# A change to a kernel

A Trainium2 kernel in raw Bass. Each change is traced through the code before it is run; then its result is given, and at the end why.

## The inputs

From the reference program:

~~~python
D_MODEL = 2048
BATCH = 1
SEQ = 256
DEPTH = 1
ATTN_HEAD_DIM = 64
D_ATTN = D_MODEL // 2
N_ATTN_HEADS = D_ATTN // ATTN_HEAD_DIM
ROT_DIM = ATTN_HEAD_DIM // 4
ROPE_THETA = 500000.0
DILATED_PATTERNS = ((128, 1), (512, 4), (2048, 16))
ATTN_BLOCK = 128
SSM_HEAD_DIM = 64
D_SSM = D_MODEL // 2
N_SSM_HEADS = D_SSM // SSM_HEAD_DIM
SSM_GROUPS = 4
SSM_STATE = 128
CONV_WIDTH = 4
SSD_CHUNK = 128
D_CONV = D_SSM + 2 * SSM_GROUPS * SSM_STATE
DT_MIN = 1e-3
DT_MAX = 1e-1
D_MIX = D_ATTN + D_SSM
D_IN = 3 * D_ATTN + D_SSM + D_CONV + N_SSM_HEADS
N_MEM = 256
N_CROSS_HEADS = 4
CROSS_HEAD_DIM = 128
D_CROSS = N_CROSS_HEADS * CROSS_HEAD_DIM
D_FF = 4 * D_MODEL
EPS = 1e-6
PLE_DIM = 256
RMS_EPS = 1e-6
N_HEADS = 16
QK_NOPE_DIM = 128
QK_ROPE_DIM = 64
V_HEAD_DIM = 128
QK_HEAD_DIM = QK_NOPE_DIM + QK_ROPE_DIM
Q_LORA_RANK = 768
KV_LORA_RANK = 512
ROPE_THETA_2 = 10000.0
Q_BLOCK = 128
D_RNN = D_MODEL
RNN_BLOCKS = 16
RNN_BLOCK_DIM = D_RNN // RNN_BLOCKS
LRU_C = 8.0
def setup_inputs(seed=0):
    out = dict(first_inputs(seed))
    for name, value in second_inputs(seed + 1).items():
        if name != "x":
            out[name + "_2"] = value
    return out
def setup_inputs(seed=0):
    import zlib
    import numpy as np
    out = dict(_drawn_inputs(seed))
    spreads = {}
    factors = {'g_q': 4.307,
     'g_k': 3.848,
     'g_attn_out': 3.756,
     'conv_b': 3.072,
     'g_ssm_out': 4.007,
     'g_cross': 8.0,
     'g_mem': 8.0,
     'g_cq': 8.0,
     'g_ck': 8.0,
     'g_mlp': 2.855,
     'b_gate_2': 62.296,
     'q_norm_2': 8.0,
     'kv_norm_2': 5.996,
     'conv_b_2': 41.584,
     'b_rg_a_2': 200.0,
     'b_rg_x_2': 64.0,
     'ple_norm_2': 200.0,
     'w_rg_a_2': 64.0,
     'w_rg_x_2': 7.306,
     'lru_lambda_2': 60.336,
     'ffn_norm_2': 8.0,
     'w_peer_q_2': 4.476,
     'peer_subkeys_2': 4.473,
     'peer_u_2': 4.93,
     'peer_v_2': 4.438,
     'p_2': 6.385,
     'w_ple_gate_2': 8.0,
     'w_ple_proj_2': 6.396}
    for name, (base, spread) in spreads.items():
        noise = np.random.default_rng([zlib.crc32(name.encode()), seed]).standard_normal(out[name].shape)
        drawn = base * np.exp(spread * noise) if base else spread * noise
        out[name] = jnp.asarray(drawn.astype(out[name].dtype))
    for name, factor in factors.items():
        out[name] = (out[name] * factor).astype(out[name].dtype)
    return out
~~~

## The kernel

This version passes the check below. Parts that the changes do not touch are left out, as marked.

~~~python
from contextlib import ExitStack
import numpy as np
import concourse.bass as bass
from concourse import mybir
F32 = mybir.dt.float32
U32 = mybir.dt.uint32
I32 = mybir.dt.int32
R32 = mybir.dt.float32r
ALU = mybir.AluOpType
ACT = mybir.ActivationFunctionType
AXX = mybir.AxisListType.X
NEG = -1e30
EPS = 1e-6
T = 256
UNIT = 1024
NRAW = 3
NPAIR = 5
CONSTS = [("ident", 128), ("ones", 128), ("rot2", 128), ("triu", 128), ("sel1", 7), ("mask", 384),
          ("iota", 16), ("invf", 8), ("eps", 1), ("eps128", 1), ("minus_half", 1)]
VECS = [("g_mix", 16), ("g_cross", 16), ("g_mem", 16), ("g_mlp", 16), ("attn_norm", 16), ("ffn_norm", 16),
# ... lines 21 to 25 left out
LAYERS = [("w_ck", 4, 8, 128, 2, False), ("w_cv", 4, 4, 256, 4, True), ("w_v", 8, 4, 256, 4, True),
          ("w_qk", 16, 4, 256, 4, True), ("w_dt", 1, 8, 128, 2, False), ("w_xbc", 16, 8, 128, 2, False),
          ("w_z", 8, 8, 128, 2, False), ("w_out", 16, 8, 128, 2, False), ("w_cq", 4, 8, 128, 2, False),
          ("w_co", 16, 4, 256, 1, False), ("w_up0", 32, 8, 128, 2, False), ("w_down0", 16, 8, 128, 4, False),
          ("w_up1", 32, 8, 128, 2, False), ("w_down1", 16, 8, 128, 4, False), ("w2_low", 11, 8, 128, 2, False),
          ("w2_xr", 16, 8, 128, 2, False), ("w2_yr", 16, 8, 128, 2, False), ("w2_gr", 16, 8, 128, 2, False),
          ("w2_ga", 16, 8, 128, 2, False), ("w2_rnn_o", 16, 8, 128, 2, False), ("w2_uq", 24, 6, 128, 1, False),
# ... lines 33 to 38 stand in the diff
    for name, n in items:
        out[name] = (at, n)
        at += n
    return out, at
class Layer:
# ... lines 44 to 49 stand in the diff
        self.order = [(b, p) for b in range(self.blocks) for p in range(self.parts)]
        if self.name in LATE:
            self.order[:6] = [(b, p) for p in range(2) for b in range(3)]
    def after(self, unit, j):
        return self.done0 + (unit - self.unit0) * self.per + j + 1
    def done(self, c):
        b, j = divmod(c, self.per)
        return self.after(self.unit0 + self.order.index((b, self.parts - 1)), j)
# ... lines 58 to 76 left out
SQ = counted([("mem", 2), ("ssm3", 1), ("g_mlp", 16), ("q_norm", 2), ("kv_norm", 1), ("ple_norm", 8)])
# ... lines 78 to 80 left out
NORM = counted([("mem", 1), ("g_mix", 1), ("attn", 1), ("ssm0", 1), ("ssm1", 1), ("ssm2", 1), ("ssm3", 1), ("g_cross", 1), ("g_mlp", 1), ("attn_norm", 1),
# ... lines 82 to 86 left out
RXN = {"mem": 1, "g_mix": 2, "g_cross": 3, "g_mlp": 4, "attn_norm": 5, "ffn_norm": 6, "ple_norm": 7}
NORMED = counted([(n, 16) for n in ("g_mix", "g_cross", "g_mlp", "attn_norm", "ffn_norm", "ple_norm")])
CAUSAL = ((0, 128), (128, 256))
class Engine:
    def __init__(self, e, own=None):
        self.e, self.own, self.n, self.met, self.last = e, own, 0, {}, None
    def wait_ge(self, sem, n):
        if n > self.met.get(id(sem), 0):
            self.met[id(sem)] = n
            self.e.wait_ge(sem, n)
    def prev(self):
        if self.last is not None:
            self.wait_ge(*self.last)
    def done(self, ins, sig=None):
        if sig is None:
            self.n += 1
            sig = (self.own, self.n)
        ins.then_inc(sig[0], 1)
        self.last = sig
# ... lines 106 to 108 left out
def drain(g):
    for _ in g:
        pass
# ... lines 112 to 127 left out
def build(nc, A, out):
    ctx = ExitStack()
    with ctx:
        def sb(name, shape, dt=F32):
            return ctx.enter_context(nc.sbuf_tensor(name, shape, dt))
        def sem(name):
            return ctx.enter_context(nc.semaphore(name))
        co, ncon = offsets(CONSTS)
        vo, nvec = offsets(VECS)
        L, NUNITS = stream()
        STREAM = [A[n[:5]][int(n[5:])] if n[:5] in ("w2_uk", "w2_uv") else A[n][b * a.parts + p]
                  for n, a in L.items() for b, p in a.order]
        X = sb("X", [128, 16, T])
        with nc.sbuf_tensor("HF", [128, 2, 16 * T], F32) as HF:
            pass
        HS = sb("HS", [128, 2, 16 * T], R32)
        with nc.sbuf_tensor("BIG", [128, 20480], F32) as BIG:
            pass
        BIGR = sb("BIGR", [128, 20480], R32)
# ... lines 147 to 149 left out
        HL = sb("HL", [128, NPAIR, 2, UNIT], R32)
# ... lines 151 to 156 left out
        TMP = sb("TMP", [128, 2, 1024])
# ... lines 158 to 160 left out
        KEEP = sb("KEEP", [128, 4, T])
# ... lines 162 to 164 left out
        RX, CX = KEEP[:, 2, :], KEEP[:, 3, :]
        PS = [ctx.enter_context(nc.psum_tensor(f"ps{i}", [128, 512], F32)) for i in range(8)]
        norm_bank, tr_bank, out_bank = PS[3][:, :], PS[6][:, :], PS[7][:, :]
        def bank(L, c):
            return PS[(L.chunk0 + c) % 3][:, :]
# ... lines 170 to 181 left out
        def bigr(o, n):
            return BIGR[:, o:o + n * T].rearrange("p (c t) -> p c t", t=T)
        def tmp(i):
            return TMP[:, i, :].rearrange("p (c t) -> p c t", t=T)
        hs = [HS[:, j, :].rearrange("p (c t) -> p c t", t=T) for j in range(2)]
# ... lines 187 to 192 stand in the diff
        pin = [HS[:, 0, 2048:2560].rearrange("p (c t) -> p c t", t=T),
               HS[:, 0, 2560:3072].rearrange("p (c t) -> p c t", t=T)]
        MEM = chunks(16384, 16)
        QT, QK = chunks(0, 8), chunks(0, 16)
        VT = big(4096, 2048).rearrange("p (i d) -> p i d", i=2)
# ... lines 198 to 232 left out
        Q2 = [BIGR[:, o:o + T] for o in (7680, 7936, 10496, 10752)]
        KHI, KLO = bigr(19712, 1)[:, 0, :], bigr(19968, 1)[:, 0, :]
        os_ = [bigr(0, 16), HS[:, :, :].rearrange("p a b -> p (a b)")[:, 2048:6144].rearrange("p (c t) -> p c t", t=T)]
# ... lines 236 to 269 left out
        last = [3, pair[2], pair[3], 4, 0, 1, 2, 3, pair[2], pair[3]]
        NG = len(gathers)
        def buffer(q):
            return q % 4 if q < 16 else early[(q - 16) % 10] if q < NG - 10 else last[q - NG + 10]
# ... lines 274 to 293 left out
        s_hi, s_lo, s_mm = sem("unit_high"), sem("unit_low"), sem("products_done")
        s_bank = [sem(f"bank{i}_evacuated") for i in range(3)]
# ... lines 296 to 299 left out
        s_nhi, s_nlo, s_rx = sem("normed_high"), sem("normed_low"), sem("rstd_ready")
        s_rb = sem("head_rstd_ready")
        s_v, s_a = sem("vector_op"), sem("scalar_op")
# ... lines 303 to 306 left out
        s_acs, s_acshi, s_acslo = sem("decay_sums"), sem("decay_sums_high"), sem("decay_sums_low")
        s_zs, s_conv, s_silu = sem("z_silu"), sem("conv_done"), sem("xbc_silu")
        s_seg, s_segx, s_ssw, s_sst = sem("segments"), sem("segments_exp"), sem("ssd_weights"), sem("ssd_gated")
        s_memhi, s_memlo = sem("mem_high"), sem("mem_low")
        s_half, s_mxa, s_mxs = sem("rms_scaled"), sem("attn_cut"), sem("ssm_cut")
# ... lines 312 to 317 stand in the diff
        s_yhi, s_ys = sem("y_high"), sem("y_cut")
        s_low, s_lowhi, s_lowcut = sem("low_scaled"), sem("low_high"), sem("low_cut")
        s_kr, s_qp = sem("kr_roped"), sem("qp_roped")
        s_ohi, s_mixin, s_mixhi, s_mix = (sem("o_high"), sem("mix_in"), sem("mix_high"),
                                                sem("mix_cut"))
# ... lines 323 to 340 left out
        def sig_bank(L, c):
            g = L.chunk0 + c
            return s_bank[g % 3], g // 3 + 1
# ... lines 344 to 352 left out
        def sync(e):
# ... lines 354 to 359 left out
            for u in range(NRAW, NUNITS):
# ... lines 361 to 363 left out
                if u in (4, 5):
                    for i in (2 * u - 8, 2 * u - 7):
                        e.dma_start(X[:, 4 * i:4 * i + 4, :], A["xT"][:, 4 * i:4 * i + 4, :]).then_inc(s_x[i], 16)
                if u == 6:
                    e.dma_start(POSI, A["positions"]).then_inc(s_pos, 16)
                if u == L["w2_low"].unit0 + 6:
                    e.wait_ge(s_mm, L["w_down1"].end())
# ... lines 371 to 375 left out
                if u == L["w_pq"].unit0 + 4:
                    e.wait_ge(s_mm, L["w2_out"].end())
                    e.dma_start(SK, A["subkeys"]).then_inc(s_sk, 16)
                if u == L["w2_pp"].unit0 + 4:
                    e.wait_ge(s_mm, L["w_pq"].end())
# ... lines 381 to 387 left out
        def gpsimd(e):
            g = Engine(e, s_g)
            def square_sums(name, m, n=16):
                for c in range(0, n, m):
# ... lines 392 to 394 left out
                    for j in range(m):
# ... lines 396 to 399 left out
                        else:
                            g.done(e.tensor_tensor(NSUM[:, :], NSUM[:, :], sq[:, j, :], ALU.add), sig)
            for i in range(8):
# ... lines 403 to 409 left out
                elif i < 4:
                    g.done(e.tensor_tensor(RS[:, 0, :], MEM[:, i, :], MEM[:, i, :], ALU.mult))
                    g.prev()
                    g.done(e.tensor_tensor(NSUM[:, :], NSUM[:, :], RS[:, 0, :], ALU.add))
                else:
                    g.done(e.tensor_tensor(NSUM[:, :], NSUM[:, :], tmp(1)[:, i - 4, :], ALU.add),
# ... lines 416 to 422 left out
            def chunk_sums(name, groups, m):
                for j in range(groups):
                    g.wait_ge(s_psq, PSQ[name] + j + 1)
                    for c in range(m):
                        sig = (s_padd, PSQ[name] + j + 1) if c == m - 1 else None
                        if j + c == 0:
                            continue
                        g.prev()
                        g.done(e.tensor_tensor(NSUM[:, :], tmp(0)[:, 0, :] if (j, c) == (0, 1) else NSUM[:, :], tmp(j)[:, c, :],
                                               ALU.add), sig)
# ... lines 433 to 443 left out
            for q, (table, n, k) in enumerate(gathers):
                i, h = divmod(n, 8)
                slot, count, before = place[q]
# ... lines 447 to 453 left out
                elif slot >= 4:
                    after = pair.index(slot) if slot > 4 else 4
                    e.wait_ge(s_mm, unit_end[L["w2_pp"].unit0 + (after if after < 4 else -1)])
# ... lines 457 to 461 left out
        def tensor(e):
# ... lines 463 to 467 left out
            def mm(o, l, r, start, stop):
                return e.matmul(o, l, r, start=start, stop=stop, skip_group_check=True)
# ... lines 470 to 472 left out
            def bank_done(L, c):
                pe.wait_ge(*sig_bank(L, c))
# ... lines 475 to 477 left out
            def dense(L, src, evac=None, bg=None, norm=None):
                for u in range(L.unit0, L.unit0 + L.units):
                    block, part = L.order[u - L.unit0]
                    pe.wait_ge(s_lo, u + 1)
                    wh, wl = HL[:, u % NPAIR, 0, :], HL[:, u % NPAIR, 1, :]
                    for j in range(L.per):
                        c = block * L.per + j
                        g = L.chunk0 + c
# ... lines 486 to 494 stand in the diff
                                mm(o, xh, wh[:, w], first, False)
                                mm(o, xh, wl[:, w], False, False)
                                p = mm(o, xl, wh[:, w], False, last)
                            else:
                                w = slice(k * L.cw + j * 128, k * L.cw + j * 128 + 128)
                                mm(o, wh[:, w], xh, first, False)
                                mm(o, wh[:, w], xl, False, False)
                                p = mm(o, wl[:, w], xh, False, last)
                        p.then_inc(s_mm, 1)
                        if norm is not None and u == L.unit0:
                            norm()
                        if part == L.parts - 1:
                            if evac is not None:
                                evac(c)
                            have[L.name] = c + 1
                    if L.tokens or u < L.unit0 + L.units - 1:
                        step(bg)
            def normed(name):
                def src(k):
                    pe.wait_ge(s_nlo, NORMED[name] + k + 1)
                    return hs[0][:, k, :], hs[1][:, k, :]
                return src
            def cut_by(x, sem, count):
# ... lines 518 to 523 stand in the diff
                    pe.wait_ge(s_nfree, n)
                pe.wait_ge(s_square, q + 1)
                for k in range(m):
                    p = mm(norm_bank[:, 0:T], con("ones"), sq[:, k, :], first and k == 0, last and k == m - 1)
                p.then_inc(s_sq, 1)
            def norm_end(name, groups=16):
                pe.wait_ge(s_padd, PSQ[name] + groups)
                pe.wait_ge(s_nfree, NORM[name])
                mm(norm_bank[:, 0:T], con("ones"), NSUM[:, :], True, True).then_inc(s_nsum, 1)
# ... lines 533 to 538 left out
            def mem_sum():
                pe.wait_ge(s_con, 16)
                pe.wait_ge(s_padd, PSQ["mem"] + 1)
                mm(norm_bank[:, 0:T], con("ones"), NSUM[:, :], True, False)
                for j in range(2):
                    pe.wait_ge(s_square, SQ["mem"] + j + 1)
                    for k in range(4):
                        p = mm(norm_bank[:, 0:T], con("ones"), tmp(j)[:, k, :], False, j == 1 and k == 3)
                    p.then_inc(s_sq, 1)
            def first():
# ... lines 549 to 556 left out
                columns(RX, RXN["g_mix"], TURN["rx"])
# ... lines 558 to 560 left out
            def head_rstd(nch, k, q):
                score_free(k)
                pe.wait_ge(s_hsquare, q + 1)
                for c in range(nch):
                    p = mm(score_bank(k)[0:nch, 0:T], con("sel1")[:, 3 - c:3 - c + nch], tmp(1)[:, c, :], c == 0, c == nch - 1)
# ... lines 566 to 580 left out
            def softmax_head(name, h, score, P, PT, vl, lo, rows, ahead=2):
# ... lines 582 to 596 left out
                mm(ob[:, 0:T], vl(0), PT[:, 0:T], True, False)
                mm(ob[:, 128:T], vl(1), PT[:, T:T + 128], False, True).then_inc(s_out, 1)
                yield
            def attn(h):
                c, lo = h // 2, 64 * (h % 2)
                def score(b):
                    pe.wait_ge(s_free3, TURN3["qk"] + 2 * (h // 4) + 2)
                    for i, (at, w) in enumerate(CAUSAL):
                        p = mm(b[:, at:at + w], QK[lo:lo + 64, c, i * 128:i * 128 + 128], QK[lo:lo + 64, 8 + c, 0:w],
                               True, True)
                    return p
                if h == 0:
                    bank_done(L["w_v"], 7)
                yield from softmax_head("attn", h, score, AP_[h % 4], APT,
                                        lambda kt: VT[:, kt, h * 64:h * 64 + 64], lo, 64, 3)
            def turned3(src, t):
                pe.wait_ge(s_free3, t)
                for o, x in src:
                    p = tr(o, x)
                p.then_inc(s_turn3, 1)
            def turned(src, t):
                pe.wait_ge(s_tfree, t)
                for j, s in enumerate(src):
# ... lines 620 to 642 left out
            def ssd_head(h):
# ... lines 644 to 659 left out
                mm(score_bank(k)[:, 0:T], sel, ACS_HALVES[1], False, True).then_inc(s_score, 1)
# ... lines 661 to 664 left out
                mm(tr_bank[:, 0:64], BT[:, g * 128:g * 128 + 128], XW, True, True).then_inc(s_turn, 1)
# ... lines 666 to 671 left out
                mm(ob[:, 128:T], PV, ECS[h % 3], False, True).then_inc(s_out, 1)
# ... lines 673 to 752 left out
            def mixers():
                yield from first()
# ... lines 755 to 758 left out
            mem = cut_by(memh, s_memlo, lambda k: k + 1)
# ... lines 760 to 763 left out
            for name in ("w_v", "w_qk", "w_dt", "w_xbc", "w_z"):
                dense(L[name], normed("g_mix"), None, g_bg)
# ... lines 766 to 773 left out
            def ending():
# ... lines 775 to 779 left out
                drain(g_bg)
# ... lines 781 to 784 left out
            drain(g_end)
# ... lines 786 to 788 left out
            def cross(h):
# ... lines 790 to 794 left out
                bank_done(L["w_cv"], 3)
                bank_done(L["w_cq"], h)
                for i in range(2):
                    p = mm(score_bank(k)[:, i * T:i * T + T], CQ[:, h, i * 128:i * 128 + 128], CK[:, h, :], True, True)
# ... lines 799 to 801 left out
                for i in range(2):
                    p = mm(norm_bank[:, 2 * h + i:2 * h + i + 1], tmp(0)[:, h, i * 128:i * 128 + 128], con("ones")[:, 0:1], True,
# ... lines 804 to 816 left out
                for kt in range(2):
                    p = mm(out_bank[:, 0:T], CV[:, kt, h * 128:h * 128 + 128], CPT[:, kt * T:kt * T + T], kt == 0, kt == 1)
# ... lines 819 to 821 left out
            dense(L["w_cq"], normed("g_cross"), evac_cq, g_cr, lambda: norm_end("g_cross"))
            drain(g_cr)
            def mlp_squares():
                yield
                for c in range(16):
                    ones(NORM["g_mlp"], SQ["g_mlp"] + c, sq_slot(c, 1), 1, c == 0, c == 15)
                    if c % 2:
                        yield
# ... lines 830 to 837 stand in the diff
                    while xr[0] < c0 + 4:
                        yield
                    yield
                    for c in range(c0, c0 + 4):
                        k = SCORE["rglru"] + c
# ... lines 843 to 845 left out
                        mm(score_bank(k)[:, 0:T], WRG[:, c * 128:c * 128 + 128], XR[:, c, :], True, True)
                        mm(score_bank(k)[:, T:2 * T], WRG[:, 2048 + c * 128:2048 + c * 128 + 128], XR[:, c, :], True,
# ... lines 848 to 855 left out
            dense(L["w2_xr"], normed("attn_norm"), evac_xr, g_rg)
            dense(L["w2_yr"], normed("attn_norm"), None, g_rg)
            drain(g_rg)
            dense(L["w2_gr"], normed("attn_norm"))
            dense(L["w2_ga"], normed("attn_norm"))
            def rope2(k, buf):
                score_free(k)
                mm(score_bank(k)[:, 0:T], con("rot2"), buf, True, True).then_inc(s_score, 1)
            def low_norms():
                yield from rms_steps("q_norm", 0, [4, 2], 0, 6)
                yield from rms_steps("kv_norm", 0, [4], 0, 4)
                bank_done(L["w2_low"], 10)
                rope2(SCORE["kr"], KR[:, 0, :])
            g_low = low_norms()
            dense(L["w2_rnn_o"], cut_by(ys, s_ys, lambda k: k // 4 + 1), None, g_low)
            drain(g_low)
            dense(L["w2_uq"], cut_by(cqs, s_lowcut, lambda k: (k + 1) // 2 + 1))
            low = cut_by(cks, s_lowcut, lambda k: (k + 1) // 2 + 5)
            def mla(h):
                def score(b):
                    pe.wait_ge(s_qp, h // 2 + 1)
                    pe.wait_ge(s_kr, 1)
                    bank_done(L["w2_uq"], h)
                    bank_done(L[f"w2_uk{h // 2}"], h % 2)
                    for i, (at, w) in enumerate(CAUSAL):
                        mm(b[:, at:at + w], QN[:, h, i * 128:i * 128 + 128], K2[:, h, 0:w], True, False)
                        mm(b[:, at:at + w], Q2[h % 4][:, i * 128:i * 128 + 128], KHI[:, 0:w], False, False)
                        p = mm(b[:, at:at + w], Q2[h % 4][:, i * 128:i * 128 + 128], KLO[:, 0:w], False, True)
                    return p
                def value(kt):
                    bank_done(L[f"w2_uv{h // 2}"], kt)
# ... lines 887 to 889 left out
            for i in range(8):
                dense(L[f"w2_uk{i}"], low)
                bank_done(L["w2_uq"], 16 + i)
# ... lines 893 to 897 left out
            dense(L["w2_ao"], cut_by(os_, s_ofree, lambda k: OUTS["mla"] + k + 1), None, g_ml)
            def rows():
# ... lines 900 to 905 left out
                columns(RX, RXN["ffn_norm"], TURN["ffn"])
                yield
            g_row = rows()
            dense(L["w2_out"], cut_by(mix, s_mix, lambda k: k + 1), None, g_row)
            def scoring():
                for h in range(8):
# ... lines 912 to 915 left out
                    bank_done(L["w_pq"], 2 * h + 1)
                    score_free(k)
                    for i in range(2):
                        for c in (2 * h, 2 * h + 1):
                            o = i * 256 + c % 2 * 128
                            p = mm(score_bank(k)[:, o:o + 128], PQ[:, c % 8, i * 128:i * 128 + 128],
# ... lines 922 to 933 left out
            drain(g_sc)
# ... lines 935 to 994 left out
            mm(norm_bank[:, 0:T], con("ones"), sq_slot(15, 1)[:, 0, :], False, True).then_inc(s_nsum, 1)
        @block.scalar
        def scalar(e):
# ... lines 998 to 1009 left out
            def copy(o, i, sig=None):
                s.prev()
                s.done(e.copy(o, i), sig)
            def bank_done(L, c):
                s.wait_ge(*sig_bank(L, c))
            def high(u):
                if made[0] <= u < NUNITS:
# ... lines 1017 to 1019 left out
                    if u >= NPAIR:
                        s.wait_ge(s_mm, unit_end[u - NPAIR])
                    copy(HL[:, u % NPAIR, 0, 0:n], RAW[:, u % NRAW, 0:n], (s_hi, u + 1))
            def dense(L, evac=None, bg=None):
                for u in range(L.unit0, L.unit0 + L.units):
                    block, part = L.order[u - L.unit0]
                    if L.name != "w2_pp" or u + 4 < L.unit0 + L.units:
                        high(u + 4)
                    if part == L.parts - 1:
                        for c in range(block * L.per, block * L.per + L.per):
                            if evac is not None:
                                evac(c)
                            have[L.name] = c + 1
                    if L.tokens or u < L.unit0 + L.units - 1:
                        step(bg)
# ... lines 1035 to 1054 left out
            def norm_end(name, L=None):
# ... lines 1056 to 1058 left out
                s.wait_ge(s_nlo, NORMED[name] + 16)
# ... lines 1060 to 1071 left out
            def first():
# ... lines 1073 to 1173 left out
            def rms_steps(name, n, src, sizes, j0, r, div, half, halves, hi, sem, war, t0=0):
                sem_sq, q = (s_psq, PSQ[name]) if name in PSQ else (s_square, SQ[name] + j0)
                for j, m in enumerate(sizes):
                    act(tmp((j + t0) % 2)[:, 0:m, :], src[:, 4 * j:4 * j + m, :], ACT.Square, (sem_sq, q + j + 1))
# ... lines 1178 to 1187 left out
                for j, (c, m) in enumerate(rms_groups(hi.shape[1])):
                    s.wait_ge(s_half, half + j + 1)
                    copy(hi[:, c:c + m, :], tmp((j + halves) % 2)[:, 0:m, :], (sem, half + j + 1))
# ... lines 1191 to 1286 left out
            def evac_v(c):
                block, i = divmod(c, 2)
                s.wait_ge(s_mm, L["w_v"].done(c))
                s.wait_ge(s_tfree, TURN["rx"] + 1)
                act(VT[:, i, 256 * block:256 * block + 256], bank(L["w_v"], c)[:, 0:256], ACT.Identity, sig_bank(L["w_v"], c),
                    scale=SM[:, 289 + i:290 + i])
            def evac_z(c):
                if c % 2:
                    bank_done(L["w_z"], c)
                    act(Z[:, c - 1:c + 1, :], Z[:, c - 1:c + 1, :], ACT.Silu, (s_zs, c // 2 + 1))
            def evac_qk(c):
                block, i = divmod(c, 2)
                G, a = divmod(block, 2)
                s.wait_ge(s_mm, L["w_qk"].done(c))
                if G >= 2:
                    s.wait_ge(s_turn3, TURN3["qk"] + 2 * G - 2)
                act(TG[G % 2][:, 512 * i + 256 * a:512 * i + 256 * a + 256], bank(L["w_qk"], c)[:, 0:256], ACT.Identity,
                    sig_bank(L["w_qk"], c), scale=SM[:, 289 + i:290 + i])
            def evac_cv(c):
                block, i = divmod(c, 2)
                s.wait_ge(s_mm, L["w_cv"].done(c))
                s.wait_ge(s_tfree, TURN["mem"] + 1)
                act(CV[:, i, 256 * block:256 * block + 256], bank(L["w_cv"], c)[:, 0:256], ACT.Identity,
                    sig_bank(L["w_cv"], c), scale=SM[:, 291 + i:292 + i])
# ... lines 1311 to 1321 left out
            def ending():
# ... lines 1323 to 1327 left out
                drain(g_bg)
                yield
                s.wait_ge(s_mxs, 8)
                bank_done(L["w_ck"], 3)
# ... lines 1332 to 1334 left out
            drain(g_end)
# ... lines 1336 to 1339 left out
            def cross(h):
# ... lines 1341 to 1343 left out
                bank_done(L["w_cq"], h)
# ... lines 1345 to 1356 left out
                copy(CPT, tr_bank, (s_tfree, t + 1))
                yield
                s.wait_ge(s_out, OUTS["cross"] + h + 1)
                copy(cx[0][:, h, :], out_bank[:, 0:T], (s_cxhi, h + 1))
# ... lines 1361 to 1366 left out
            drain(g_cr)
            dense(L["w_co"], residual("g_mlp", L["w_co"]))
            norm_end("g_mlp", L["w_up0"])
            s.wait_ge(s_mm, L["w_co"].end())
            for half in range(2):
# ... lines 1372 to 1377 stand in the diff
                dense(up, evac_up)
                if half:
                    s.wait_ge(s_hid, 64)
                dense(L[f"w_down{half}"], residual("attn_norm", L["w_down1"]) if half else None)
            norm_end("attn_norm", L["w2_low"])
            s.wait_ge(s_lin, 2)
# ... lines 1384 to 1415 left out
            def y_high(n):
                s.wait_ge(s_ym, n + 1)
                copy(ys[0][:, 4 * n:4 * n + 4, :], XR[:, 4 * n:4 * n + 4, :], (s_yhi, n + 1))
            def evac_yr(c):
                if c % 4 == 1 and c > 4:
                    y_high(c // 4 - 1)
                if c % 4 == 3:
                    bank_done(L["w2_yr"], c)
# ... lines 1424 to 1427 left out
            drain(g_rg)
            def gate(L, G_, o, n):
                def evac(c):
                    bank_done(L, c)
# ... lines 1432 to 1437 left out
            s.wait_ge(s_mm, L["w2_ga"].end())
# ... lines 1439 to 1446 left out
            drain(g_low)
            s.wait_ge(s_mm, L["w2_rnn_o"].end())
            bank_done(L["w2_rnn_o"], 15)
            def evac_uq(c):
                s.wait_ge(s_mm, L["w2_uq"].done(c))
                copy(QN[:, c, :] if c < 16 else QP[:, c - 16, :], bank(L["w2_uq"], c)[:, 0:T], sig_bank(L["w2_uq"], c))
            dense(L["w2_uq"], evac_uq)
            def key(L, i):
                def evac(c):
                    s.wait_ge(s_mm, L.done(c))
                    copy(K2[:, 2 * i + c, :], bank(L, c)[:, 0:T], sig_bank(L, c))
                return evac
            def value(L, i):
                def evac(c):
                    s.wait_ge(s_mm, L.done(c))
                    copy(V2[c][:, 256 * i:256 * i + 256], bank(L, c)[:, 0:256], sig_bank(L, c))
# ... lines 1463 to 1478 left out
            s.wait_ge(s_mm, L["w2_ao"].end())
# ... lines 1480 to 1513 left out
            def evac_pq(c):
                s.wait_ge(s_mm, L["w_pq"].done(c))
# ... lines 1516 to 1520 left out
            drain(g_sc)
            s.wait_ge(s_mm, L["w_pq"].end())
            s.wait_ge(s_p, 16)
            copy(pin[0], PTF, (s_phi, 1))
            def evac_pr(c):
                s.wait_ge(s_mm, L["w2_pp"].done(c))
# ... lines 1527 to 1559 left out
            for j in range(4):
# ... lines 1561 to 1563 left out
                for c in range(4 * j, 4 * j + 4):
                    act(hg[0][:, c, :], X[:, c, :], ACT.Identity, (s_nhi, NORMED["ple_norm"] + c + 1),
                        scale=vec("ple_norm", c))
            s.wait_ge(s_nlo, NORMED["ple_norm"] + 16)
            s.wait_ge(s_sq, SQ["ple_norm"] + 8)
            act(RX, PS[7][:, 0:T], ACT.Sqrt, (s_nfree, NORM["ple_norm"] + 1), bias=con("eps"), scale=1.0 / 2048)
            def evac_pg(c):
                bank_done(L["w2_pg"], c)
# ... lines 1572 to 1576 left out
                act(OUT[:, c, :], X[:, c, :], ACT.Identity, (s_xg, c + 1), scale=vec("final_norm", c))
# ... lines 1578 to 1582 left out
        def vector(e):
# ... lines 1584 to 1596 left out
            def tt(o, a, b, op, sig=None):
                v.prev()
                v.done(e.tensor_tensor(o, a, b, op), sig)
            def stt(o, a, s, b, op0, op1, sig=None):
                v.prev()
                v.done(e.scalar_tensor_tensor(out=o, in0=a, scalar=s, in1=b, op0=op0, op1=op1), sig)
            def copy(o, i, sig=None):
                v.prev()
                v.done(e.tensor_copy(o, i), sig)
# ... lines 1606 to 1614 left out
            def bank_done(L, c):
                v.wait_ge(*sig_bank(L, c))
# ... lines 1617 to 1627 left out
            def dense(L, evac=None, bg=None):
                for u in range(L.unit0, L.unit0 + L.units):
                    unit[0] = u
                    block, part = L.order[u - L.unit0]
                    if L.name != "w_cq" and (L.name != "w2_pp" or u + 3 < L.unit0 + L.units):
                        low(u + 3)
                    if part == L.parts - 1:
                        for c in range(block * L.per, block * L.per + L.per):
                            if evac is not None:
                                evac(c)
                            have[L.name] = c + 1
                    if L.name == "w_cq":
                        low(u + 3)
                    if L.tokens or u < L.unit0 + L.units - 1:
                        step(bg)
            def scaled(o, L, c, sig=None, rows=128):
                v.wait_ge(s_mm, L.done(c))
                tt(o, bank(L, c)[0:rows, 0:T], RX[0:rows, :], ALU.mult, sig or sig_bank(L, c))
            def normed_low(name, c):
                n = NORMED[name] + c + 1
                hi, lo = hn_of(name)
                v.wait_ge(s_nhi, n)
                stt(lo[:, c, :], X[:, c, :], vec(name, c), hi[:, c, :].bitcast(F32), ALU.mult, ALU.subtract, (s_nlo, n))
            def norm_end(name, L=None):
# ... lines 1652 to 1654 left out
                    low(L.unit0 + 4)
                else:
                    ahead()
                v.wait_ge(s_nfree, NORM[name] + 1)
# ... lines 1659 to 1664 stand in the diff
                    add_x(L, c)
                    if c:
                        normed_low(name, c - 1)
                return evac
            def columns(c0, t):
                v.wait_ge(s_turn, t + 1)
                copy(SM[:, c0:c0 + 2], tr_bank[:, 0:256:128], (s_tfree, t + 1))
            def first():
# ... lines 1673 to 1684 left out
                copy(POS, POSI)
                for j, ph in enumerate((0.25, 0.0)):
# ... lines 1687 to 1689 left out
                    ts(TURNS, ANG, float(np.float32(1 / (2 * np.pi))), ph, ALU.mult, ALU.add)
                    ts(TURNS, TURNS, 12582912.0, None, ALU.add)
                    ts(TURNS, TURNS, 12582912.0, None, ALU.subtract)
                    for cst in (6.28125, 0.0019340515136718750, 1.2556659146e-06):
                        stt(ANG, TURNS, -cst, ANG, ALU.mult, ALU.add)
                    ts(ANG, ANG, float(np.float32(ph * 2 * np.pi)), float(np.float32(np.pi)), ALU.add, ALU.min)
# ... lines 1696 to 1700 left out
                copy(CS4[:, 0, :, 8:16], CS4[:, 0, :, 0:8])
                copy(CS4[:, 1, :, 8:16], CS4[:, 1, :, 0:8])
# ... lines 1703 to 1708 left out
            def prepared(G):
# ... lines 1710 to 1712 left out
                total(SS, TMP[:, 0, :].rearrange("p (a d) -> p a d", d=64), ALU.add, False)
                t = SS.rearrange("p (i a) -> p i a", i=2)
                ts(t[:, :, 0:4], t[:, :, 0:4], 64 * EPS, None, ALU.add)
                ts(t[:, :, 4:8], t[:, :, 4:8], 1.0 / 64, EPS, ALU.mult, ALU.add, (s_gsum, G + 1))
# ... lines 1717 to 1729 left out
                tt(h[:, :, :, 0:16], RP[0], RP[1], ALU.add, (s_qkr, G + 1))
# ... lines 1731 to 1734 left out
            def softmax_head(name, h, P, ring, scale, ahead=2):
# ... lines 1736 to 1739 left out
                stt(P[:, 0:384], score_bank(k)[:, 0:384], scale, con("mask"), ALU.mult, ALU.add, sig_score(k))
# ... lines 1741 to 1846 left out
            def rms_steps(name, n, src, sums, r, gain, half, halves, hi, lo, sem, j0):
# ... lines 1848 to 1855 left out
                for j in range(len(groups) + lag):
                    if j < len(groups):
                        c0, m = groups[j]
                        buf = tmp((j + halves) % 2)
# ... lines 1860 to 1863 left out
                    if i >= 0:
                        c0, m = groups[i]
                        v.wait_ge(s_halfhi, half + i + 1)
# ... lines 1867 to 1930 left out
            def mixers():
                yield from first()
# ... lines 1933 to 1935 left out
            for i in range(4):
                for c in range(4 * i, 4 * i + 4):
                    v.wait_ge(s_memhi, c + 1)
                    stt(memh[1][:, c, :], MEM[:, c, :], vec("g_mem", c), memh[0][:, c, :].bitcast(F32), ALU.mult, ALU.subtract,
# ... lines 1940 to 1950 left out
            def conv(L, n, o, w, b, sig):
                scaled(CX, L, n)
                ts(o, CX, w(3), b, ALU.mult, ALU.add)
                for j in (1, 2, 3):
                    stt(o[:, j:T], CX[:, 0:T - j], w(3 - j), o[:, j:T], ALU.mult, ALU.add, sig if j == 3 else None)
# ... lines 1956 to 1958 left out
            def evac_dt(c):
                scaled(DT, dt, c, None, 16)
                ts(DT, DT, vec("dt_bias")[0:16, :], None, ALU.add)
            def evac_ck(c):
                v.wait_ge(s_mm, L["w_ck"].done(c))
                tt(CK[:, c, :], bank(L["w_ck"], c)[:, 0:T], KEEP[:, 0, :], ALU.mult, sig_bank(L["w_ck"], c))
# ... lines 1965 to 1975 left out
            def ending():
# ... lines 1977 to 1981 left out
                drain(g_bg)
# ... lines 1983 to 1986 left out
            drain(g_end)
# ... lines 1988 to 1992 left out
            def cross(h):
# ... lines 1994 to 1999 left out
                ts(d[:, 6:8], norm_bank[:, 2 * h:2 * h + 2], 128 * EPS, None, ALU.add, None, (s_cqadd, h + 1))
# ... lines 2001 to 2020 left out
            drain(g_cr)
            dense(L["w_co"], residual("g_mlp", L["w_co"]))
            norm_end("g_mlp", L["w_up0"])
            for half in range(2):
                up, down = L[f"w_up{half}"], L[f"w_down{half}"]
# ... lines 2026 to 2032 stand in the diff
                dense(down, residual("attn_norm", down) if half else lambda c: add_x(down, c))
            norm_end("attn_norm", L["w2_low"])
            ts(NSP, vec("lam", 0, 16), -1.0, None, ALU.mult)
            drain(log1p_exp(NSP, *[SM[:, 272 + 16 * i:288 + 16 * i] for i in range(4)], 2))
            ts(NSP, NSP, -8.0, None, ALU.mult)
            dense(L["w2_low"], lambda c: scaled(LOW[:, c, :], L["w2_low"], c))
            def rglru():
                for c0 in range(0, 16, 4):
# ... lines 2041 to 2057 left out
                    stt(RM, tmp(1), 1.0, RM, ALU.add, ALU.mult, (s_rgs, n))
# ... lines 2059 to 2065 left out
                    for j in range(4):
                        scan(XR[:, c0 + j, :], RA[:, j, :], RI[:, j, :], ALU.mult, ALU.add, (s_y, c0 + j + 1))
# ... lines 2068 to 2097 left out
            drain(g_rg)
            dense(L["w2_gr"], evac_gr)
            dense(L["w2_ga"], lambda c: scaled(GA_[:, c, :], L["w2_ga"], c))
            def rope2(k, buf, sig=None):
# ... lines 2102 to 2105 left out
                tt(buf, buf, CS1[:, 0, :], ALU.mult)
                tt(buf, buf, rt, ALU.add, sig)
            def low_norms():
# ... lines 2109 to 2111 left out
                copy(KHI, KR[:, 0, :])
                tt(KLO, KR[:, 0, :], KHI.bitcast(F32), ALU.subtract, (s_kr, 1))
            def evac_yo(c):
                v.wait_ge(s_mm, L["w2_rnn_o"].done(c))
                v.wait_ge(s_gate, c + 1)
                tt(GR[:, c, :], GR[:, c, :], bank(L["w2_rnn_o"], c)[:, 0:T], ALU.mult, sig_bank(L["w2_rnn_o"], c))
            g_low = low_norms()
            dense(L["w2_rnn_o"], evac_yo, g_low)
            drain(g_low)
# ... lines 2121 to 2137 left out
            def evac_ao(c):
                v.wait_ge(s_mm, L["w2_ao"].done(c))
# ... lines 2140 to 2202 left out
            def arrived(q):
                slot, count, _ = place[q]
                v.wait_ge(s_row[slot], 16 * count)
# ... lines 2206 to 2295 left out
            drain(g_ex)
# ... lines 2297 to 2447 left out
~~~

## The check

Each version is built for the chip and then run in the instruction-level simulator with its race detector on. The run must end, and the outputs must be finite and agree with the reference within bounds. A version can fail by a data race, a semaphore race, a deadlock, NaN or inf, wrong values, a read of memory that it has not written, or a refusal by the build. The simulator fills memory that was never written with NaN and refuses most reads of bytes that still belong to an earlier tile.

## Change 1, to the kernel above

~~~diff
--- before.py
+++ after.py
@@ -33,6 +33,7 @@
           *UKV, ("w2_ao", 16, 8, 128, 2, False),
           ("w2_out", 16, 8, 128, 2, False), ("w_pq", 16, 8, 128, 2, False), ("w2_pp", 16, 2, 512, 1, False),
           ("w2_pg", 16, 8, 128, 2, False)]
+WIDE = ("w_up0", "w_down0", "w_up1", "w_down1")
 LATE = ("w_ck", "w_out", "w2_ao", "w2_pg")
 def offsets(items):
     at, out = 0, {}
@@ -44,6 +45,7 @@
     def __init__(self, row, unit0, chunk0, done0):
         self.name, self.n, self.K, self.cw, self.parts, self.tokens = row
         self.per = 2 if self.tokens else self.cw // 128
+        self.wide = self.name in WIDE
         self.blocks = self.n // self.per
         self.units = self.blocks * self.parts
         self.unit0, self.chunk0, self.done0 = unit0, chunk0, done0
@@ -187,6 +189,8 @@
         mxa, mxs = [bigr(4096, 8), bigr(2048, 8)], [bigr(6144, 8), bigr(18432, 8)]
         memh = [bigr(0, 16), bigr(12288, 16)]
         cx, hid = [bigr(8192, 4), bigr(9216, 4)], [bigr(0, 32), bigr(8192, 32)]
+        hs_pair = HS[:, :, :].rearrange("p j (c t) -> p j c t", t=T)
+        hid_pair = BIGR[:, 0:16384].rearrange("p (j c t) -> p j c t", j=2, t=T)
         cqs = [HS[:, :, :].rearrange("p a b -> p (a b)")[:, o:o + 1536].rearrange("p (c t) -> p c t", t=T) for o in (2048, 3584)]
         ys, cks = [bigr(4096, 16), bigr(0, 16)], [bigr(9472, 4), bigr(8192, 4)]
         mix, hg = [bigr(4096, 16), bigr(11008, 16)], [hs[0], bigr(4096, 16)]
@@ -312,6 +316,7 @@
         s_cxhi = sem("cross_high")
         s_cqsq, s_cqsum, s_cqadd, s_crt = sem("cq_squares"), sem("cq_squares_summed"), sem("cq_means"), sem("cq_roots")
         s_hsq, s_hhi, s_hid = sem("hidden_squared"), sem("hidden_high"), sem("hidden_cut")
+        s_upper = sem("upper_half_copied")
         s_xr, s_rgm, s_rga, s_rgs, s_rgq, s_y = (sem("xr_conv"), sem("rg_mult"),
                                                        sem("rg_exp"), sem("rg_arg"), sem("rg_sqrt"), sem("rg_scanned"))
         s_gelu, s_ym, s_gin, s_gate = sem("y_gelu"), sem("y_gated"), sem("gate_in"), sem("gate_sigmoid")
@@ -486,9 +491,20 @@
                         if part == 0 and g >= 3:
                             pe.wait_ge(s_bank[g % 3], g // 3)
                         o = bank(L, c)[:, 0:256]
+                        both = bank(L, c).rearrange("p (j t) -> p j t", j=2)
                         for k in range(L.K):
-                            xh, xl = src(part * L.K + k)
+                            x = src(part * L.K + k)
                             first, last = part == 0 and k == 0, part == L.parts - 1 and k == L.K - 1
+                            if L.wide:
+                                w = slice(k * L.cw + j * 128, k * L.cw + j * 128 + 128)
+                                if last:
+                                    mm(o, wl[:, w], x[:, 0, :], False, False)
+                                    p = mm(both, wh[:, w], x, False, True)
+                                else:
+                                    mm(both, wh[:, w], x, first, False)
+                                    p = mm(o, wl[:, w], x[:, 0, :], False, False)
+                                continue
+                            xh, xl = x
                             if L.tokens:
                                 w = slice(k * 256, k * 256 + 256)
                                 xh, xl = xh[:, j * 128:j * 128 + 128], xl[:, j * 128:j * 128 + 128]
@@ -518,6 +534,11 @@
                 def src(k):
                     pe.wait_ge(sem, count(k))
                     return x[0][:, k, :], x[1][:, k, :]
+                return src
+            def pairs(x, sem, count):
+                def src(k):
+                    pe.wait_ge(sem, count(k))
+                    return x[:, :, k, :]
                 return src
             def ones(n, q, sq, m, first, last):
                 if first:
@@ -830,8 +851,8 @@
             g_sq = mlp_squares()
             dense(L["w_co"], cut_by(cx, s_ofree, lambda k: OUTS["cross"] + k + 1), None, g_sq)
             for half in range(2):
-                dense(L[f"w_up{half}"], normed("g_mlp"), None, None, None if half else lambda: drain(g_sq))
-                dense(L[f"w_down{half}"], cut_by(hid, s_hid, lambda k: 32 * half + k + 1))
+                dense(L[f"w_up{half}"], pairs(hs_pair, s_nlo, lambda k: NORMED["g_mlp"] + k + 1), None, None, None if half else lambda: drain(g_sq))
+                dense(L[f"w_down{half}"], pairs(hid_pair, s_hid, lambda k: 32 * half + k + 1))
             dense(L["w2_low"], normed("attn_norm"), None, None, lambda: norm_end("attn_norm"))
             def rglru():
                 for c0 in range(0, 16, 4):
@@ -1372,6 +1393,8 @@
                 up = L[f"w_up{half}"]
                 def evac_up(c):
                     n, buf = 32 * half + c + 1, tmp(c % 2)
+                    s.wait_ge(s_mm, up.done(c))
+                    copy(buf[:, 3, :], bank(up, c)[:, T:2 * T], (s_upper, n))
                     bank_done(up, c)
                     act(buf[:, 1, :], buf[:, 0, :], ACT.Square)
                     copy(hid[0][:, c, :], buf[:, 1, :], (s_hhi, n))
@@ -1659,6 +1682,8 @@
                 recip(RX, RX, (s_rx, RXN[name]))
             def add_x(L, c):
                 v.wait_ge(s_mm, L.done(c))
+                if L.wide:
+                    tt(X[:, c, :], X[:, c, :], bank(L, c)[:, T:2 * T], ALU.add)
                 tt(X[:, c, :], X[:, c, :], bank(L, c)[:, 0:T], ALU.add, sig_bank(L, c))
             def residual(name, L):
                 def evac(c):
@@ -2026,7 +2051,9 @@
                 def evac_up(c):
                     n, buf = 32 * half + c + 1, tmp(c % 2)
                     v.wait_ge(s_mm, up.done(c))
-                    stt(buf[:, 0, :], bank(up, c)[:, 0:T], 0.0, RX, ALU.max, ALU.mult, sig_bank(up, c))
+                    v.wait_ge(s_upper, n)
+                    tt(buf[:, 2, :], bank(up, c)[:, 0:T], buf[:, 3, :], ALU.add, sig_bank(up, c))
+                    stt(buf[:, 0, :], buf[:, 2, :], 0.0, RX, ALU.max, ALU.mult)
                     v.wait_ge(s_hhi, n)
                     tt(hid[1][:, c, :], buf[:, 1, :], hid[0][:, c, :].bitcast(F32), ALU.subtract, (s_hid, n))
                 dense(up, evac_up)
~~~

### Trace

1. Hunks, in order.
 - `WIDE` names the four mlp layers and `self.wide` marks them.
 - `hs_pair` is a view of HS, `hid_pair` a view of BIGR columns 0 to 16383.
 - `s_upper` is a new semaphore.
 - PE `dense`: wide layers write the whole bank (512 columns) with `wh`, and its lower 256 columns with `wl`.
 - `pairs` is a new source function. The up and down calls use it.
 - Scalar `evac_up`: new copy of bank columns 256 to 511 into `buf[:, 3, :]`, signalling `s_upper`.
 - Vector `add_x`: a second addition from the upper columns for wide layers.
 - Vector `evac_up`: one `stt` from PSUM becomes a `tt` into `buf[:, 2, :]` that carries `sig_bank`, then an `stt` into `buf[:, 0, :]` with no signal argument.

2. Views. HS is [128, 2, 4096], so `"p j (c t) -> p j c t"` gives [128, 2, 16, 256]. `x[:, :, k, :]` is [128, 2, 256], the same bytes as `hs[0][:, k, :]` and `hs[1][:, k, :]`. The up layers have K=8 and 2 parts, so k runs 0 to 15. `hid_pair` splits 16384 into 2 x 32 x 256: j=0 starts at 0 and j=1 at 8192, matching `bigr(0, 32)` and `bigr(8192, 32)`. The down layers have K=8 and 4 parts, so k runs 0 to 31. Both fit.

3. Source waits. The up call waits `s_nlo` at `NORMED["g_mlp"] + k + 1`, exactly what `normed` used. The down call waits `s_hid` at `32 * half + k + 1`, as before. The increment of `s_nlo` follows a wait on `s_nhi`, so both halves are written; `s_hid` likewise follows `s_hhi`.

4. Accumulation. Does the lower-half product disturb the upper half? For up chunk 0: part 0, k=0 issues `mm(both, ..., first=True, False)`, then `mm(o, ...)` with start False. The PSUM page of the Trainium skill says that a first matmul clears the bits of the whole 2 KiB bank and sets those it writes. It covers all 512 columns, so later matmuls add everywhere. At part 1, k=7, `o` comes first and `both` last. First and last never coincide with K=8. The sums are: lower = wh·xh + wl·xh, upper = wh·xl. Their total equals the old three products.

5. Matmul shape. Output is 512 fp32, one bank, at the limit and not over it. Moving operand is 128 x 2 x 256 = 512 columns, also allowed. `per` is 128 // 128 = 1, so j = 0 and `w` spans 128 weights of `wh`. The bank is one of PS[0..2], each [128, 512], so the rearrangement is legal.

6. Bank release. `pe.wait_ge(s_bank[g % 3], g // 3)` guards reuse. In `add_x`, the upper read comes first and the lower read carries `sig_bank`. Each `tt` begins with `v.prev()`, so X is updated in sequence and the release follows both reads. Each has one PSUM input and one SBUF input, so the two-PSUM-input problem does not arise.

7. Bank in `evac_up`. Scalar waits `s_mm` at `up.done(c)`, reads the upper columns, increments `s_upper` to n. Vector waits `s_upper` at n before reading the lower columns. The two engines' reads of one bank are thus ordered, so there is no collision, and the release on the `tt` follows both.

8. TMP slots. `tmp(i)` is 4 x 256, so indices 2 and 3 exist. Could slot 3 of tmp(0) still hold a square PE is summing? `drain(g_sq)` is run in unit 0 of w_up0, and `s_mm` at `up.done(0)` comes only after unit 1. Matmuls complete in program order, so that closes. Slot 3 at c=2 is rewritten after scalar has passed `bank_done(up, 0)`, signalled by the `tt` that read it. In `evac_up` slot 2 is used by vector only, with `prev` between.

9. Deadlock. For c=0, half=0: scalar copy → `s_upper`=1 → vector `tt` → bank signal → scalar Square → copy → `s_hhi`=1 → vector subtract. Nothing points backwards. For c=31, half=1, n=64: the same chain. `s_upper` has one incrementing engine and rises by 1 each time.

10. The hand-off of `buf[:, 0, :]`. Who tells scalar that it is written? Scalar:
 `bank_done(up, c)`
 `act(buf[:, 1, :], buf[:, 0, :], ACT.Square)`
 The only cross-engine wait there is on `sig_bank(up, c)`. In the old vector code that signal was carried by the `stt` writing `buf[:, 0, :]`, so the wait covered both the bank and the buffer. Now:
 `tt(buf[:, 2, :], ..., ALU.add, sig_bank(up, c))`
 `stt(buf[:, 0, :], buf[:, 2, :], 0.0, RX, ALU.max, ALU.mult)`
 The signal fires when the `tt` completes. The `stt` has `sig=None`, so `Engine.done` increments vector's own semaphore, which scalar does not wait for here.

11. Run c=0. The `tt` finishes and the bank semaphore reaches its value. Vector's `prev()` passes, and the `stt` starts writing `buf[:, 0, :]`. Scalar's `bank_done` passes on the same increment, and Square starts reading `buf[:, 0, :]`. Both engines run together on the same 256 columns of TMP. Does a later wait order them? Vector's `v.wait_ge(s_hhi, n)` comes after the `stt`; it puts the Square before the subtract and not after the `stt`. Scalar's own `prev` concerns its own last op, the `s_upper` copy. Nothing closes this pair. At c=2 the reuse direction is covered by `s_hhi`, but the read-after-write is open again, and so for each of the 64 chunks.

12. Would another result come first? The slot holds finite older data at c=0, a square from the norm, so NaN is not indicated. Stale values could give wrong numbers, but the race detector sees the unordered write and read at the first chunk of w_up0. The total of semaphores is not printed in full; one more is a small addition.

13. Weighing. The arithmetic, shapes, bank release and waits on sources hold. The fault is the moved signal: scalar reads `buf[:, 0, :]` with no order against vector's `stt`. It is present on every schedule in w_up0, chunk 0. The forecast is a data race in SBUF, with wrong values only as its consequence.

Verdict before the run: it fails with a data race (chance of passing: 3 in 100).

### Result

The version failed with a data race.

~~~text
RaceCondition: Single-core race (core 0)
READ(TMP) without proper synchronization with prior op WRITE(TMP) which is DVE instruction #730, but this READ is only synchronized with DVE instructions through #729.
Prior Instruction I-32280 : DVE TensorScalarPtr wait:S[bank0_evacuated]>=32 out=[dt.float32@TMP_set:[[2048, 128], [1, 256]]] in=[dt.float32@TMP_set+512:[[2048, 128], [1, 256]], 0, dt.float32@KEEP_set+512:[[1024, 128], [1, 256]]] op0=AluOpType.max reverse0=False op1=AluOpType.mult reverse1=False apply_transpose=False is_tensor_scalar_addr=False is_scalar_tensor_tensor=True is_tensor_tensor_scan=False negate_second_output=False  update:S[vector_op]++1
Current Instruction I-25591 : ACT Activation wait:S[upper_half_copied]>=1 out=[dt.float32@TMP_set+256:[[2048, 128], [1, 256]]] in=[dt.float32@TMP_set:[[2048, 128], [1, 256]], 0, 1, 0] func=ActivationFunctionType.Square  update:S[scalar_op]++1
~~~

## Trying a fix

Steps 10 and 11 found this. I-32280 is the `stt` at w_up0 chunk 0 (93 // 3 + 1 = 32 on bank0), DVE #730; #729 is the signalling `tt`. I-25591 is the Square. Putting `sig_bank` on the `stt` orders both buffer and bank.

~~~diff
--- before.py
+++ after.py
@@ -2053,6 +2053,6 @@
                     v.wait_ge(s_mm, up.done(c))
                     v.wait_ge(s_upper, n)
-                    tt(buf[:, 2, :], bank(up, c)[:, 0:T], buf[:, 3, :], ALU.add, sig_bank(up, c))
-                    stt(buf[:, 0, :], buf[:, 2, :], 0.0, RX, ALU.max, ALU.mult)
+                    tt(buf[:, 2, :], bank(up, c)[:, 0:T], buf[:, 3, :], ALU.add)
+                    stt(buf[:, 0, :], buf[:, 2, :], 0.0, RX, ALU.max, ALU.mult, sig_bank(up, c))
                     v.wait_ge(s_hhi, n)
                     tt(hid[1][:, c, :], buf[:, 1, :], hid[0][:, c, :].bitcast(F32), ALU.subtract, (s_hid, n))
~~~

`bank_done` in scalar now passes only after `buf[:, 0, :]` is written. `prev` puts the `tt` before the `stt`, so the bank release still follows the reads of the bank and of slots 2 and 3. Each chunk still increments its bank semaphore once, and scalar raises `s_upper` before waiting, so no cycle arises. The remaining risk is a fault in the later wide layers or in left-out users of TMP. Chance of passing: 88 in 100.

The patched version passed the check.

The run bears the forecast out: in the simulator the pair is ordered and nothing hidden behind it showed; the patched version was not run on a chip. The patch cures the fault. It holds each bank through the `stt`, which no longer reads PSUM, so it gives up overlap between that instruction and the next use of the bank. The chunk does not rest on left-out lines: the Square waits for `upper_half_copied` at 1, which is n=1, and by `sig_bank` a count of 32 on bank0 belongs to g=93.

## Why change 1 failed

The rule: a signal proves the instruction that carries it, and what that instruction waited for, but not a later one on the same engine. It comes from the code's wait and signal pairs and from the message.

A chip would be exposed too: the Trainium skill's architecture page calls unsynchronised concurrent access by engines a real hazard. The failing version was not run on a chip, so wrong values there are not shown.

The trace in hindsight. The forecast before the first run was right. Steps 10 and 11 decided it, and they hold.

Recounted: 512 columns per bank, k to 15 and to 31, n=64 at the last chunk, and 64 chunks in all agree with the code.

Step 12 rests on a guess: "a square from the norm" as the older content of the slot depends on `sq_slot`, which is left out. The pass of the patched version, with the same matmuls, views, extra copy and new `s_upper`, settles in the simulator the doubts of steps 2 to 9, apart from the release on the `tt`, which the patch moved to the `stt`, and the semaphore total.

To carry over. When one instruction that carried a signal is split in two, list every wait on that signal and what each waiter then touches. A bank-release signal may also have been the only announcement of the SBUF result.
